# A change to a kernel

A Trainium2 kernel in Tile. Each change is traced through the code before it is run; then its result is given, and at the end why.

## The inputs

From the reference program:

~~~python
D_MODEL = 1024
BATCH = 1
SEQ = 512
DEPTH = 2
GRID_W = 64
CTX_LEN = 256
EPS = 1e-6
N_BRANCH = 4
BRANCH_W = D_MODEL // 2
CHUNK = GRID_W
CONV_W = 4
CONV_LEFT = 2
RG_W = BRANCH_W
RG_BLOCKS = 8
RG_BW = RG_W // RG_BLOCKS
RG_C = 8.0
GLA_H = 4
GLA_DK = BRANCH_W // (2 * GLA_H)
GLA_DV = BRANCH_W // GLA_H
GLA_RANK = 16
GLA_GATE_NORM = 16.0
HG_H = 4
HG_DK = 128
HG_DV = BRANCH_W // HG_H
ML_H = 4
ML_DK = BRANCH_W // ML_H
ML_DV = BRANCH_W // ML_H
N_GROUPS = 4
EXPERTS_PER_GROUP = 4
N_EXPERTS = N_GROUPS * EXPERTS_PER_GROUP
TOP_K = 2
D_EXPERT = D_MODEL // 2
MOE_BLOCK = 128
IN_WIDTH = sum(w for _, w in IN_PARTS)
kernel_name = 'hybrid_bidir_recurrent_hmoe_dit'
~~~

The reference program's inputs, by name, type and shape:

~~~text
x: float32 [1, 512, 1024]
c: float32 [1, 1024]
ctx: float32 [1, 256, 1024]
c_ctx: float32 [1024]
ada_w: float32 [2, 1024, 6144]
ada_b: float32 [2, 6144]
norm_mix_g: float32 [2, 1024]
norm_ffn_g: float32 [2, 1024]
w_in: float32 [2, 1024, 7216]
rg_conv_w: float32 [2, 4, 512]
rg_conv_b: float32 [2, 512]
rg_gate_w: float32 [2, 2, 2, 8, 64, 64]
rg_gate_b: float32 [2, 2, 2, 512]
rg_lambda: float32 [2, 2, 512]
gla_w_lr: float32 [2, 2, 16, 256]
gla_b_lr: float32 [2, 2, 256]
gla_norm_g: float32 [2, 128]
hgrn_lb_logits: float32 [2, 2, 512]
hgrn_norm_g: float32 [2, 128]
ml_conv_w: float32 [2, 4, 1024]
ml_conv_b: float32 [2, 1024]
ml_gate_b: float32 [2, 2, 2, 4]
ml_norm_g: float32 [2, 128]
w_branch: float32 [2, 4, 512, 1024]
w_merge: float32 [2, 1024, 4096]
b_merge: float32 [2, 4096]
w_out: float32 [2, 1024, 1024]
moe_w_group: float32 [2, 1024, 4]
moe_b_group: float32 [2, 4]
moe_w_expert: float32 [2, 1024, 16]
moe_b_expert: float32 [2, 16]
moe_w1: float32 [2, 16, 1024, 512]
moe_w3: float32 [2, 16, 1024, 512]
moe_w2: float32 [2, 16, 512, 1024]
final_norm_g: float32 [1024]
~~~

## The kernel

This version passes the check below. Parts that the changes do not touch are left out, as marked.

~~~python
from contextlib import ExitStack
import concourse.bass as bass
import concourse.tile as tile
from concourse import mybir
F32 = mybir.dt.float32
R32 = mybir.dt.float32r
BF16 = mybir.dt.bfloat16
I32 = mybir.dt.int32
AF = mybir.ActivationFunctionType
A = mybir.AluOpType
AX = mybir.AxisListType
PSUM = bass.MemoryType.PSUM
DRAM = bass.MemoryType.DRAM
ET = mybir.EngineType
D = 1024
KD = 8
NCTX = 256
NLAT = 512
TOK = NCTX + NLAT
NCH = TOK // 128
EPS = 1e-6
NE = 16
DE = 512
TW = 784
WT = 1024
OFF = {}
# ... lines 27 to 33 left out
PACK = (("norm_mix_g", 8), ("rg_conv_w", 16), ("rg_conv_b", 4), ("rg_gate_b", 16), ("rg_lambda", 8),
        ("gla_b_lr", 4), ("gla_norm_g", 1), ("hgrn_norm_g", 1), ("ml_norm_g", 1), ("ml_conv_w", 32),
        ("ml_conv_b", 8), ("norm_ffn_g", 8))
FFN_FIRST = False
class Carve:
    def __init__(self, k):
        self.k, self.cur, self.off = k, None, TW
    def tile(self, shape, dt=F32, name="", tag=None, bufs=1):
        n = 1
        for d in shape[1:]:
            n *= d
        w = n if dt != BF16 else (n + 1) // 2
        if self.off + w > TW:
            self.cur, self.off = self.k.t(), 0
        v = self.cur[: shape[0], self.off : self.off + w]
        self.off += w
        if dt != F32:
            v = v.bitcast(dt)[:, :n]
        if len(shape) == 3:
            v = v.rearrange("p (a b) -> p a b", b=shape[2])
        elif len(shape) == 4:
            v = v.rearrange("p (a b c) -> p a b c", b=shape[2], c=shape[3])
        return v
class Kern:
    def __init__(self, tc, ctx, ins, out):
# ... lines 59 to 64 left out
        self.V, self.S, self.G, self.T = nc.vector, nc.scalar, nc.gpsimd, nc.tensor
        self.cst = ctx.enter_context(tc.tile_pool(name="cst", bufs=1))
        self.wp = ctx.enter_context(tc.tile_pool(name="wp", bufs=1))
        self.dr = ctx.enter_context(tc.tile_pool(name="dr", bufs=1, space=DRAM))
        self.ps = ctx.enter_context(tc.tile_pool(name="ps", bufs=1, space=PSUM))
        self.n = 0
    def nm(self, s):
        self.n += 1
        return f"{s}{self.n}"
    def psum(self, tag):
        bufs = {"mm": 4, "sc": 2, "oo": 2}[tag]
        return self.ps.tile([128, 512], F32, name=self.nm(tag), tag=tag, bufs=bufs)
    def ct(self, shape, dt=F32, name="c"):
        return self.cst.tile(shape, dt, name=self.nm(name))
    def t(self):
        return self.mx.tile([128, TW], F32, name=self.nm("t"), tag="t", bufs=self.t_bufs)
    def tt(self):
        return self.t()[:, :TOK]
    def b24(self, dt=F32):
        return self.bp.tile([128, 8 * TOK], dt, name=self.nm("b"), tag="b24", bufs=3)
    def act(self, out, in_, func, scale=1.0, bias=0.0):
        if isinstance(bias, float) and bias not in (0.0, 1.0):
            bias = self.bias_col(bias)[: out.shape[0]]
        return self.S.activation(out, in_, func, bias=bias, scale=scale)
    def bias_col(self, v):
        if v not in self.bcols:
            c = self.ct([128, 1], name="bc")
            self.G.memset(c, v)
            self.bcols[v] = c
        return self.bcols[v]
    def consts(self):
        G, V = self.G, self.V
        self.bcols = {}
        self.ident = self.ct([128, 128], name="id")
        G.memset(self.ident, 1.0)
        G.affine_select(self.ident, self.ident, [[1, 128]], A.is_equal, 0.0, base=0, channel_multiplier=-1)
        ji = self.ct([128, 128], I32, name="ji")
        jj = self.ct([128, 128], I32, name="jj")
        G.iota(ji, [[1, 128]], base=0, channel_multiplier=0)
        G.iota(jj, [[0, 128]], base=0, channel_multiplier=1)
        V.tensor_tensor(ji, ji, jj, A.bitwise_xor)
        tmp = jj.bitcast(F32)
        self.lvl = {}
        for b in (8, 16, 32, 64):
# ... lines 109 to 111 left out
            V.tensor_tensor(m, m, tmp, A.mult)
            self.lvl[b] = m.bitcast(I32)
        self.dgm = {}
        for b in (8, 16):
            for d in (0, 1):
                m = self.ct([128, 128], name="dg")
                V.tensor_scalar(m, ji, float(b), None, A.is_lt)
                s = 1 if d == 0 else -1
                G.affine_select(m, m, [[s, 128]], A.is_ge, 0.0, base=0, channel_multiplier=-s)
                self.dgm[b, d] = m
        self.big = []
        for d in (0, 1):
            m = self.ct([128, 128], name="bg")
            G.memset(m, 0.0)
            s = 1 if d == 0 else -1
            G.affine_select(m, m, [[s, 128]], A.is_ge, 1e30, base=0, channel_multiplier=-s)
            self.big.append(m)
        self.mk = self.ct([128, TOK + 1], name="mk")
# ... lines 130 to 133 left out
        for d in (0, 1):
            m = self.ct([8, 1], name="sd")
            G.memset(m, 1.0)
            s = -1 if d == 0 else 1
            G.affine_select(m, m, [[0, 1]], A.is_ge, 0.0, base=3 if d == 0 else -4, channel_multiplier=s)
            self.seld.append(m)
    def params(self, l):
        ins, G, V, T = self.ins, self.nc.scalar if l == 0 else self.G, self.V, self.T
        rows = self.ct([128, 128], name="prow")
        P = {}
# ... lines 144 to 169 left out
        P = {k: cols[:, a : a + n] for k, (a, n) in P.items()}
# ... lines 171 to 222 left out
    def rsqrt(self, pool, x, n, scale):
        V = self.V
        w = pool.tile([128, 3, 24], F32, name=self.nm("rs"), tag="rs", bufs=3)
        a, y, z = w[:, 0, :n], w[:, 1, :n], w[:, 2, :n]
        V.tensor_scalar(a, x, scale, EPS, A.mult, A.add)
        V.tensor_scalar(y.bitcast(I32), a.bitcast(I32), 1, None, A.logical_shift_right)
        V.tensor_scalar(y.bitcast(I32), y.bitcast(I32), -1.0, float(0x5F3759DF), A.mult, A.add)
        for _ in range(3):
            V.scalar_tensor_tensor(z, y, -0.5, y, A.mult, A.mult)
            V.tensor_tensor(z, z, a, A.mult)
            V.scalar_tensor_tensor(y, z, 1.5, y, A.add, A.mult)
        return y
    def wt(self, dt=F32):
        return self.wp.tile([128, WT], dt, name=self.nm("w"), tag="w", bufs=9)
    def split(self, raw, eng=None):
        n = raw.shape[1]
        h = self.wt(R32)[:, :n]
        lo = self.wt(R32)[:, :n]
        self.S.copy(h, raw)
        (eng or self.V).tensor_tensor(lo, raw, h.bitcast(F32), A.subtract)
        return h, lo
    def wload(self, src, kt, nc_, eng=None):
        raw = self.wt()[:, : kt * nc_]
        (eng or self.nc.sync).dma_start(raw.rearrange("p (k n) -> p k n", n=nc_), src.rearrange("(k p) n -> p k n", p=128))
        h, lo = self.split(raw)
        return h.rearrange("p (k n) -> p k n", n=nc_), lo.rearrange("p (k n) -> p k n", n=nc_)
    def chunks(self, l):
        return ((0, 256), (256, 512)) if l == 0 else ((256, 512),)
    def proj(self, w, toks, kt=KD, x=None, M=128, c0=0):
        wh, wl = w
        xh, xl = x or self.u
        outs = [self.psum("mm")[:M, :n] for _, n in toks]
        for k in range(kt):
            for i, (a, b) in enumerate(((wh, xh), (wh, xl), (wl, xh))):
                for o, (t0, n) in zip(outs, toks):
                    self.T.matmul(o, a[:, k, c0 : c0 + M], b[:, k, t0 : t0 + n],
                                  start=(k == 0 and i == 0), stop=(k == kt - 1 and i == 2))
        return outs
    ALL = ((0, 256), (256, 512))
    def win(self, l, col, n=128):
        return self.ins["w_in"][l][:, col : col + n]
    def vproj(self, l, col, tiles, aug=False):
        w = [self.wload(self.ins["w_in"][l][512 * i : 512 * i + 512, col : col + 256], 4, 256) for i in (0, 1)]
        uh, ul = self.u
# ... lines 267 to 276 left out
    def evac(self, dst, outs, toks, func=AF.Copy, scale=1.0, bias=0.0, t0=0):
        for o, (a, n) in zip(outs, toks):
            self.act(dst[:, a - t0 : a - t0 + n], o, func, scale=scale, bias=bias)
    def ada_init(self):
        T, V = self.T, self.V
# ... lines 282 to 295 left out
        self.mod = [self.dr.tile([2, 6 * D], F32, name=f"mod{l}") for l in (0, 1)]
    def ada(self, l, P, groups, bias={}):
        for g in groups:
# ... lines 299 to 303 left out
            else:
                b = self.wp.tile([2, 512], F32, name=self.nm("ab"), tag="ab", bufs=2)
                self.G.dma_start(b, self.ins["ada_b"][l][sl].unsqueeze(0).to_broadcast([2, 512]))
            for q in range(4):
                raw = self.wt().rearrange("p (k n) -> p k n", n=512)
                self.nc.sync.dma_start(raw, self.ins["ada_w"][l][256 * q : 256 * q + 256, sl].rearrange("(k p) n -> p k n", p=128))
                for kk in range(2):
                    k = 2 * q + kk
                    self.T.matmul(ps, self.cc[:, k, :], raw[:, kk, :], start=k == 0, stop=k == 7)
            self.V.tensor_tensor(b, ps, b, A.add)
            if part in (0, 1, 3, 4):
# ... lines 315 to 325 left out
            if part == 4:
                gr = self.wp.tile([2, 512], F32, name=self.nm("ab"), tag="ab", bufs=2)
# ... lines 328 to 331 left out
    def modrow(self, dst, l, part, which):
        self.nc.sync.dma_start(dst, self.mod[l][which, part * D : part * D + D].unsqueeze(0).to_broadcast([128, D]))
    def norm_mix(self, l, pool, hget):
        V, S, G, T = self.V, self.S, self.G, self.T
        AB = self.AB[l]
        uh = self.b24(R32).rearrange("p (k t) -> p k t", t=TOK)
        ul = self.b24(R32).rearrange("p (k t) -> p k t", t=TOK)
        st = pool.tile([128, NCH], F32, name=self.nm("ss"), tag="ss", bufs=1)
        for c in range(0, NCH, 2):
            w = 1 if c < 2 else 0
            hs = []
            for j in (c, c + 1):
                h = hget(j)
                junk = pool.tile([128, D], BF16, name=self.nm("jk"), tag="jk", bufs=1)
                S.activation(junk, h, AF.Square, accum_out=st[:, j : j + 1])
                rs = self.rsqrt(pool, st[:, j : j + 1], 1, 1.0 / D)
                S.activation(h, h, AF.Copy, scale=rs)
                hs.append(h)
            ts = slice(c * 128, c * 128 + 256)
            for a in range(0, KD, 2):
                pt = self.psum("mm")
                for i in (0, 1):
                    for j in (0, 1):
                        T.transpose(pt[:, i * 256 + j * 128 : i * 256 + j * 128 + 128], hs[j][:, (a + i) * 128 : (a + i + 1) * 128], self.ident)
                u = pool.tile([128, 512], F32, name=self.nm("u"), tag="g", bufs=3)
                for i in (0, 1):
# ... lines 358 to 367 left out
    def yout(self, y, src, i):
        self.G.dma_start(y[i], src)
    def newy(self, l, br):
        n = TOK - self.chunks(l)[0][0]
        return self.dr.tile([4, 128, n], F32, name=f"y{l}{br}")
    def yload(self, l, y):
        t0 = self.chunks(l)[0][0]
        n = TOK - t0
        v = self.b24(R32).rearrange("p (a k t) -> p a k t", a=2, t=TOK)
        for i in range(4):
            for a, m in self.chunks(l):
                tm = self.mt()[:, :m]
                self.nc.sync.dma_start(tm, y[i][:, a - t0 : a - t0 + m])
                h = v[:, 0, i, a : a + m]
                self.S.copy(h, tm)
                self.V.tensor_tensor(v[:, 1, i, a : a + m], tm, h.bitcast(F32), A.subtract)
        return v[:, 0], v[:, 1]
    def mt(self):
        return self.mx.tile([128, 512], F32, name=self.nm("mt"), tag="mt", bufs=5)
    def rg(self, l, P):
        V, S, G, T = self.V, self.S, self.G, self.T
# ... lines 389 to 419 left out
        def second(f, bd, xb, z):
# ... lines 421 to 423 left out
            for d in (0, 1):
                th = []
                for g in (0, 1):
                    tg = next(pool8)
                    i = (2 * d + g) * 4 + f
                    for a, nn in self.ALL:
                        ps = self.psum("mm")[:, :nn]
                        T.matmul(ps, bd[:, 2 * d + g], xb[:, a : a + nn], start=True, stop=True)
                        self.act(tg[:, a : a + nn], ps, AF.Tanh, scale=0.5, bias=P["hgate_b"][:, i : i + 1])
                    th.append(tg)
# ... lines 434 to 468 left out
    def groups(self, l):
        return ((0, 3), (3, 3)) if l == 0 else ((2, 4),)
    def gscan(self, l, q, kk, cc, sg, bd, heads, vs):
        V, S, G, T = self.V, self.S, self.G, self.T
        ch3 = lambda x: x.rearrange("p (c i) -> p c i", i=128)
        t0 = 0 if l == 0 else 256
        grp = self.groups(l)
        sts = []
        for d in (0, 1):
# ... lines 478 to 483 left out
            dec = self.mx.tile([128, NCH], F32, name=self.nm("dc"), tag="dc", bufs=4)
# ... lines 485 to 493 left out
            for i in range(5):
                c, nx = order[i], order[i + 1]
                ps = self.psum("sc")
                for p0, K, h in heads:
                    T.matmul(ps[p0 : p0 + K, :128], kt[:, c * 128 + p0 : c * 128 + p0 + K], vs[h][:, c * 128 : c * 128 + 128],
                             start=True, stop=True)
                if i == 0:
                    S.copy(st[:, nx * 128 : nx * 128 + 128], ps[:, :128])
# ... lines 502 to 506 left out
        def prod(kx, qx):
            res = []
            for hi, (p0, K, h) in enumerate(heads):
                for c0, n in grp:
                    ps = self.psum("sc")
                    for j in range(n):
                        s = slice((c0 + j) * 128, (c0 + j) * 128 + 128)
                        T.matmul(ps[:, j * 128 : j * 128 + 128], kx[p0 : p0 + K, s], qx[p0 : p0 + K, s], start=True, stop=True)
                    yield hi, c0, n, ch3(ps[:, : n * 128])
        for d in (0, 1):
            B = bd // 2
            w = lambda x: x[:, t0:].rearrange("p (n i) -> p n i", i=bd)
            nb = (TOK - t0) // bd
            x1, x2 = self.tt(), self.tt()
# ... lines 521 to 536 left out
        B = bd
        while B <= 64:
            w = lambda x: x[:, t0:].rearrange("p (n s i) -> p n s i", s=2, i=B)
            nb = (TOK - t0) // (2 * B)
            x1, x2 = self.tt(), self.tt()
# ... lines 542 to 566 left out
        for hi, (p0, K, h) in enumerate(heads):
            o = self.tt()
            os.append(o)
            for c0, n in grp:
                ps = self.psum("oo")
                for j in range(n):
# ... lines 573 to 575 left out
                    rest = [d for d in (0, 1) if c != (0, 1)[d]]
                    T.matmul(po, ss[hi][:, s], vs[h][:, s], start=True, stop=not rest)
                    for d in rest:
                        T.matmul(po, qe[d][p0 : p0 + K, s], sts[d][p0 : p0 + K, s], start=False, stop=d == rest[-1])
                S.copy(o[:, c0 * 128 : (c0 + n) * 128], ps[:, : n * 128])
        return os
    def gate(self, l, gate_col, sig):
        V = self.V
# ... lines 584 to 595 left out
    def finish(self, l, o, hg, gt, y, i):
        V, S, G, T = self.V, self.S, self.G, self.T
# ... lines 598 to 604 left out
        ss = self.mx.tile([128, NCH], F32, name=self.nm("fs"), tag="fs", bufs=2)
# ... lines 606 to 616 left out
    def cumsum(self, dst, src, d, rows=128):
        mk = self.mk[:rows]
        if d == 0:
            self.V.tensor_tensor_scan(dst, mk[:, 0:TOK], src, 0.0, A.mult, A.add)
        else:
            self.V.tensor_tensor_scan(dst[:, ::-1], mk[:, TOK:0:-1], src[:, ::-1], 0.0, A.mult, A.add)
    def small_in(self, l, P):
        V, S, G, T = self.V, self.S, self.G, self.T
        raw = self.wt()
        rv = raw.rearrange("p (k n) -> p k n", n=128)
        G.memset(raw, 0.0)
        for k in range(KD):
            pass
        w = self.ins["w_in"][l]
        tmp = self.mx.tile([128, KD, 16], F32, name=self.nm("tif"), tag="tif", bufs=1)
        self.nc.sync.dma_start(tmp, w[:, OFF["ml_if"] : OFF["ml_if"] + 16].rearrange("(k p) n -> p k n", p=128))
        self.nc.sync.dma_start(rv[:, :, 0:32], w[:, OFF["gla_lr"] : OFF["gla_lr"] + 32].rearrange("(k p) n -> p k n", p=128))
        tv = tmp.rearrange("p k (d g h) -> p k d g h", d=2, g=2)
        for g, base in ((0, 32), (1, 64)):
            for d in (0, 1):
                V.tensor_copy(rv[:, :, base + 4 * d : base + 4 * d + 4], tv[:, :, d, g])
        h, lo = self.split(raw)
        o = self.proj((h.rearrange("p (k n) -> p k n", n=128), lo.rearrange("p (k n) -> p k n", n=128)), self.ALL)
# ... lines 640 to 642 left out
        rp = self.mx
        row = lambda nm: self.tt()[:8]
# ... lines 645 to 662 left out
        mp = self.mx.tile([8, 2, NCH], F32, name=self.nm("mp"), tag="mp", bufs=1)
# ... lines 664 to 673 left out
        rt = self.tt()[:40]
# ... lines 675 to 681 left out
        dm = self.dr.tile([2, 8, TOK], F32, name=f"mlr{l}")
# ... lines 683 to 687 left out
        col = self.mx.tile([128, NCH, 40], F32, name=self.nm("colt"), tag="colt", bufs=1)
        V.tensor_copy(col.rearrange("p c i -> p (c i)"), pt[:, : NCH * 40])
        return lr, col, dm
    def gla(self, l, P, lr):
        V, S, G, T = self.V, self.S, self.G, self.T
# ... lines 693 to 697 left out
        for p in (0, 1):
# ... lines 699 to 705 left out
            for d in (0, 1):
                r, e = self.tt(), self.tt()
                i = 2 * d + p
                for a, n in self.ALL:
                    ps = self.psum("mm")[:, :n]
                    T.matmul(ps, wl[:, d, 128 * p : 128 * p + 128], lr[:, a : a + n], start=True, stop=True)
                    self.act(r[:, a : a + n], ps, AF.Relu, scale=-1.0, bias=P["ngla_b"][:, i : i + 1])
                    self.act(e[:, a : a + n], ps, AF.Abs, bias=P["gla_b_lr"][:, i : i + 1])
# ... lines 714 to 718 left out
            for d in (0, 1):
                V.scalar_tensor_tensor(rr[d], rr[d], 150.0, ee[d], A.min, A.add)
                self.cumsum(ee[d], rr[d], d)
                cc.append(ee[d])
            gt = [self.gate(l, OFF["gla_g"] + 128 * (2 * p + j), False) for j in (0, 1)]
            os = self.gscan(l, q, (k, k), cc, -1.0 / 16.0, 16, ((0, 64, 0), (64, 64, 1)), vs)
            for j in (0, 1):
                self.finish(l, os[j], P["hgla_norm_g"], gt[j], y, 2 * p + j)
            yield y
    def hgrn(self, l, P):
        V, S, G, T = self.V, self.S, self.G, self.T
        y = self.newy(l, 2)
        vs = {}
        for h in range(4):
# ... lines 733 to 756 left out
            for d in (0, 1):
# ... lines 758 to 761 left out
                cc.append(c)
            gt = self.gate(l, OFF["hg_g"] + 128 * h, False)
            (o,) = self.gscan(l, q, kk, cc, 1.0, 8, ((0, 128, h),), vs)
            self.finish(l, o, P["hhgrn_norm_g"], gt, y, h)
            yield y
    def mlstm(self, l, P, col, dm):
        V, S, G, T = self.V, self.S, self.G, self.T
        y = self.newy(l, 3)
        cw, cbias = P["ml_conv_w"], P["ml_conv_b"]
        W = 129
# ... lines 772 to 774 left out
        for h in range(4):
            if h % 2 == 0:
                vs = {}
                for j in (h, h + 1):
                    vs[j] = self.t()[:, : NCH * W]
                    G.memset(vs[j].rearrange("p (c i) -> p c i", i=W)[:, :, 128:129], 1.0)
                self.vproj(l, OFF["ml_v"] + 128 * h, [vs[h], vs[h + 1]], aug=True)
            v = vs[h]
            qk = []
# ... lines 784 to 809 left out
            q, k = qk
            gt = self.gate(l, OFF["ml_o"] + 128 * h, True)
            es, kts, wis = [], [], []
            for d in (0, 1):
# ... lines 814 to 835 left out
            for d in (0, 1):
                st = self.t()[:, : NCH * W]
                order = ((0, 1, 2, 3, 4, 5), (1, 0, 5, 4, 3, 2))[d]
                for i in range(5):
                    c, nx = order[i], order[i + 1]
                    ps = self.psum("sc")[:, :W]
                    T.matmul(ps, kts[d][:, c * 128 : c * 128 + 128], v[:, c * W : c * W + W], start=True, stop=True)
                    dst = st[:, nx * W : nx * W + W]
                    if i == 0:
# ... lines 845 to 851 left out
            for c0, n in grp:
                ps = self.psum("sc")[:, : n * 128]
                for j in range(n):
                    s = slice((c0 + j) * 128, (c0 + j) * 128 + 128)
                    T.matmul(ps[:, j * 128 : j * 128 + 128], k[:, s], q[:, s], start=True, stop=True)
                for d in (0, 1):
                    s = slice(c0 * 128, (c0 + n) * 128)
                    V.tensor_tensor(es[d][:, s], es[d][:, s], ps, A.mult)
            for c0, n in grp:
                for d in (0, 1):
                    po = self.psum("oo")[:, : n * W]
                    for j in range(n):
# ... lines 864 to 866 left out
                        pc = po[:, j * W : j * W + W]
                        T.matmul(pc, es[d][:, s], v[:, c * W : c * W + W], start=True, stop=first)
                        if not first:
                            T.matmul(pc, wis[d][:, s], sts[d][:, c * W : c * W + W], start=False, stop=True)
                    dn = self.mx.tile([128, 4], F32, name=self.nm("dn"), tag="dn", bufs=3)[:, :n]
                    p3 = po.rearrange("p (c i) -> p c i", i=W)
# ... lines 873 to 884 left out
    def merge(self, l, P, br, y, acd, fin):
        V, S, G = self.V, self.S, self.G
# ... lines 887 to 889 left out
        for nt in range(8):
# ... lines 891 to 910 left out
    def outproj(self, l, P, fin, hsrc, hm):
        V, S, G, T = self.V, self.S, self.G, self.T
        c0 = self.chunks(l)[0][0] // 128
        nt = NCH - c0
        ws = (0, 1) if l == 0 else (0,)
        ah = self.b24(R32).rearrange("p (k t) -> p k t", t=TOK)
        al = self.b24(R32).rearrange("p (k t) -> p k t", t=TOK)
        H = self.b24().rearrange("p (c d) -> p c d", d=D)
        for k in range(KD):
# ... lines 920 to 928 left out
        wrs = self.t()[:, :320].rearrange("p (w k n) -> p w k n", w=2, n=20)
        for w in ws:
            V.tensor_tensor(wrs[:, w], wr, self.AF[l][:, w, 0].unsqueeze(2).to_broadcast([128, KD, 20]), A.mult)
        pk = self.psum("sc")
        for w in ws:
            for k in range(KD):
                T.matmul(pk[:, 20 * w : 20 * w + 20], self.AF[l][:, w, 1, k : k + 1].to_broadcast([128, 128]), wr[:, k],
                         start=k == 0, stop=k == KD - 1)
        kc = self.rt.tile([128, 2, 20], F32, name=self.nm("kc"), tag="kc", bufs=1)
        for w in ws:
            V.tensor_tensor(kc[:, w], pk[:, 20 * w : 20 * w + 20], P["moeb"], A.add)
        st = self.rt.tile([128, NCH, 4], F32, name=self.nm("s2"), tag="s2", bufs=1)
        pls = [self.psum("oo")[:20, :n] for _, n in self.chunks(l)]
        jk = self.t()[:, :256]
        for cg in range(4):
            s = slice(256 * cg, 256 * cg + 256)
            g1 = self.t()[:, :512].rearrange("p (w n) -> p w n", w=2)
            for w in ws:
                self.nc.sync.dma_start(g1[:, w], self.mod[l][w, 2 * D + 256 * cg : 2 * D + 256 * cg + 256].unsqueeze(0).to_broadcast([128, 256]))
            w = [self.wload(self.ins["w_out"][l][512 * i : 512 * i + 512, s], 4, 256) for i in (0, 1)]
# ... lines 949 to 975 left out
        rs = self.rt.tile([128, NCH], F32, name=self.nm("rsf"), tag="rsf", bufs=1)
# ... lines 977 to 979 left out
        lg = self.rt.tile([128, nt, 20], F32, name=self.nm("lg"), tag="lg", bufs=1)
# ... lines 981 to 987 left out
    def ffn_rows(self, l):
        rows = {}
        for w in (0, 1) if l == 0 else (0,):
            for part in (4, 3):
                for h in (0, 1):
                    r = self.t()[:, :512]
                    c = part * D + 512 * h
                    self.nc.sync.dma_start(r, self.mod[l][w, c : c + 512].unsqueeze(0).to_broadcast([128, 512]))
                    rows[w, part, h] = r
        return rows
    def norm_ffn(self, l, H, rs, u2d, rows):
        V, G = self.V, self.G
        c0 = self.chunks(l)[0][0] // 128
        for j in range(NCH - c0):
            c = c0 + j
            w = 1 if c < 2 else 0
            u2 = self.wt()
            for h in (0, 1):
                s = slice(512 * h, 512 * h + 512)
                V.scalar_tensor_tensor(u2[:, s], H[:, c, s], rs[:, j : j + 1], rows[w, 4, h], A.mult, A.mult)
                (V if j % 3 == 0 else G).tensor_tensor(u2[:, s], u2[:, s], rows[w, 3, h], A.add)
            self.nc.sync.dma_start(u2d[j * 128 : j * 128 + 128, :], u2)
    def first_max(self, rp, x, nt):
        V = self.V
        m = rp.tile([128, nt], F32, name=self.nm("fm"))
        V.tensor_reduce(m, x, AX.X, A.max)
        oh = rp.tile([128, nt, 4], F32, name=self.nm("oh"))
        V.tensor_tensor(oh, x, m.unsqueeze(2).to_broadcast([128, nt, 4]), A.is_equal)
        V.tensor_tensor(oh, oh, self.w4.unsqueeze(1).to_broadcast([128, nt, 4]), A.mult)
        k = rp.tile([128, nt], F32, name=self.nm("fk"))
        V.tensor_reduce(k, oh, AX.X, A.max)
        V.tensor_tensor(oh, oh, k.unsqueeze(2).to_broadcast([128, nt, 4]), A.is_equal)
        return m, oh
    def route(self, l, lg):
        V, S, G, T = self.V, self.S, self.G, self.T
        rp = Carve(self)
        nt = NCH - self.chunks(l)[0][0] // 128
        base = self.chunks(l)[0][0]
        NS = 2 if l == 0 else 0
        NO = 12 if l == 0 else 8
        NB = NE + NS + NO
        n2 = 2 * nt
        io = dict(allow_small_or_imprecise_dtypes=True)
        self.w4 = rp.tile([128, 4], F32, name=self.nm("w4"))
        G.iota(self.w4, [[-1, 4]], base=4, channel_multiplier=0, **io)
        one = rp.tile([128, 128], BF16, name=self.nm("one"))
        G.memset(one, 1.0)
        ls = rp.tile([128, 128], BF16, name=self.nm("ls"))
        G.affine_select(ls, one, [[1, 128]], A.is_gt, 0.0, base=0, channel_multiplier=-1)
        eid = rp.tile([128, 16], F32, name=self.nm("eid"))
        G.iota(eid, [[1, 16]], base=0, channel_multiplier=0, **io)
        ir = rp.tile([128, 128], F32, name=self.nm("ir"))
        G.iota(ir, [[1, 128]], base=0, channel_multiplier=0, **io)
        val = rp.tile([128, 2, n2], F32, name=self.nm("val"))
        for c in (0, 1):
            G.iota(val[:, 0, c * nt : c * nt + nt], [[128, nt]], base=0, channel_multiplier=1, **io)
        onesr = rp.tile([128, 16], F32, name=self.nm("onr"))
        V.memset(onesr, 1.0)
        gmax, ohg = self.first_max(rp, lg[:, :, 0:4], nt)
        t44 = rp.tile([128, nt, 4, 4], F32, name=self.nm("t44"))
        V.tensor_tensor(t44, lg[:, :, 4:20].rearrange("p j (g e) -> p j g e", e=4), ohg.unsqueeze(3).to_broadcast([128, nt, 4, 4]), A.mult)
        ein = rp.tile([128, nt, 4], F32, name=self.nm("ein"))
        V.tensor_reduce(ein, t44.rearrange("p j g e -> p j e g"), AX.X, A.add)
        m1, oh1 = self.first_max(rp, ein, nt)
        e2 = rp.tile([128, nt, 4], F32, name=self.nm("e2"))
        V.scalar_tensor_tensor(e2, oh1, -1e30, ein, A.mult, A.add)
        m2, oh2 = self.first_max(rp, e2, nt)
        OH = rp.tile([128, 2, nt, 16], F32, name=self.nm("OH"))
# ... lines 1056 to 1058 left out
        O = rp.tile([128, nt, 16], BF16, name=self.nm("O"))
        V.tensor_tensor(O, OH[:, 0], OH[:, 1], A.add)
        of = O.rearrange("p c i -> p (c i)")
# ... lines 1062 to 1064 left out
        pr = self.psum("oo")[:, : nt * 16]
        T.matmul(pr, ls, of, start=True, stop=nt == 1)
        for j in range(1, nt):
            T.matmul(pr[:, j * 16 :], one, of[:, : (nt - j) * 16], start=False, stop=j == nt - 1)
        ci = rp.tile([128, 16], I32, name=self.nm("ci"))
        V.tensor_scalar(ci, pc, -1.0, None, A.add)
        ov = rp.tile([128, 16], I32, name=self.nm("ov"))
        V.tensor_scalar(ov, ci, 7, None, A.arith_shift_right)
        ri = rp.tile([128, nt * 16], I32, name=self.nm("ri"))
        V.tensor_copy(ri, pr)
        bi_ = rp.tile([128, nt * 16], I32, name=self.nm("bi"))
# ... lines 1076 to 1079 left out
        ovf = rp.tile([128, 16], F32, name=self.nm("ovf"))
        if NS:
            c2 = rp.tile([128, 16], F32, name=self.nm("c2"))
# ... lines 1083 to 1085 left out
            cmp = rp.tile([128, 16, 16], F32, name=self.nm("cmp"))
            V.tensor_tensor(cmp, c2.unsqueeze(2).to_broadcast([128, 16, 16]), c2.unsqueeze(1).to_broadcast([128, 16, 16]), A.is_gt)
            pos = rp.tile([128, 16], F32, name=self.nm("pos"))
            V.tensor_reduce(pos, cmp, AX.X, A.add)
            top = rp.tile([128, 16], F32, name=self.nm("top"))
            V.tensor_scalar(top, pos, 13.5, None, A.is_gt)
            V.tensor_tensor(ovf, ov, top, A.subtract)
            V.tensor_scalar(ovf, ovf, 0.0, None, A.max)
        else:
            pos = eid
            V.tensor_scalar(ovf, ov, 0.0, None, A.max)
        inc = rp.tile([128, 16], F32, name=self.nm("inc"))
        V.tensor_tensor_scan(inc, onesr, ovf, 0.0, A.mult, A.add)
        exc = rp.tile([128, 16], F32, name=self.nm("exc"))
        V.tensor_tensor(exc, inc, ovf, A.subtract)
        bc = lambda x: x.unsqueeze(1).to_broadcast([128, nt, 16])
        df = rp.tile([128, 16], F32, name=self.nm("df"))
        V.scalar_tensor_tensor(df, exc, NE + NS - 1.0, pos, A.add, A.subtract)
        if NS:
            V.tensor_tensor(df, df, top, A.subtract)
        sb = rp.tile([128, nt, 16], F32, name=self.nm("sb"))
        V.tensor_tensor(sb, blk, bc(df), A.add)
        V.scalar_tensor_tensor(sb, blk, 0.0, sb, A.is_gt, A.mult)
        if NS:
            t4 = rp.tile([128, nt, 16], F32, name=self.nm("t4"))
            V.scalar_tensor_tensor(t4, blk, 1.0, bc(top), A.is_equal, A.mult)
            t5 = rp.tile([128, nt, 16], F32, name=self.nm("t5"))
# ... lines 1113 to 1116 left out
        bk = rp.tile([128, n2], F32, name=self.nm("bk"))
        rr = rp.tile([128, n2], F32, name=self.nm("rr"))
        t6 = rp.tile([128, n2, 16], F32, name=self.nm("t6"))
        b4 = lambda x: x.unsqueeze(1).to_broadcast([128, 2, nt, 16])
        for x, dst in ((sb, bk), (rm, rr)):
            V.tensor_tensor(t6.rearrange("p (c j) e -> p c j e", c=2), OH, b4(x), A.mult)
            V.tensor_reduce(dst, t6, AX.X, A.add)
        o1 = []
        for c in (0, 1):
            o = rp.tile([128, nt, 128], F32, name=self.nm("o1"))
            V.tensor_tensor(o, ir.unsqueeze(1).to_broadcast([128, nt, 128]), rr[:, c * nt : c * nt + nt].unsqueeze(2).to_broadcast([128, nt, 128]), A.is_equal)
            o1 += [o[:, j] for j in range(nt)]
        o2 = [rp.tile([128, n2, NB], F32, name=self.nm("o2")) for _ in range(3)]
        V.tensor_tensor(o2[2], ir[:, :NB].unsqueeze(1).to_broadcast([128, n2, NB]), bk.unsqueeze(2).to_broadcast([128, n2, NB]), A.is_equal)
        V.tensor_tensor(o2[0], o2[2], val[:, 0].unsqueeze(2).to_broadcast([128, n2, NB]), A.mult)
        ti = self.rt.tile([128, NB], I32, name=self.nm("ti"))
        ws = self.rt.tile([128, NB], F32, name=self.nm("ws"))
        def table(i, dst):
            pk = self.psum("oo")[:, :NB]
            for q in range(n2):
                T.matmul(pk, o1[q], o2[i][:, q], start=q == 0, stop=q == n2 - 1)
            V.tensor_copy(dst, pk)
        table(0, ti)
        slot = self.rt.tile([128, 2, nt], I32, name=self.nm("slot"))
        V.scalar_tensor_tensor(slot.rearrange("p c j -> p (c j)"), bk, 128.0, rr, A.mult, A.add)
        pe = None
        if NS:
            pq = rp.tile([1, 16, 16], F32, name=self.nm("pq"))
            V.tensor_tensor(pq, pos[0:1].unsqueeze(1).to_broadcast([1, 16, 16]), eid[0:1].unsqueeze(2).to_broadcast([1, 16, 16]), A.is_equal)
            V.tensor_tensor(pq, pq, eid[0:1].unsqueeze(1).to_broadcast([1, 16, 16]), A.mult)
            pf = rp.tile([1, 16], F32, name=self.nm("pf"))
            V.tensor_reduce(pf, pq, AX.X, A.add)
            pe = self.rt.tile([1, 16], I32, name=self.nm("pe"))
            V.tensor_copy(pe, pf)
        ex = rp.tile([128, nt, 4], F32, name=self.nm("ex"))
        V.tensor_tensor(ex, lg[:, :, 0:4], gmax.unsqueeze(2).to_broadcast([128, nt, 4]), A.subtract)
        S.activation(ex, ex, AF.Exp)
        pg = rp.tile([128, nt], F32, name=self.nm("pg"))
        V.tensor_reduce(pg, ex, AX.X, A.add)
        V.reciprocal(pg, pg)
        V.tensor_tensor(m2, m2, m1, A.subtract)
        S.activation(m2, m2, AF.Exp)
        V.tensor_scalar(m1, m2, 1.0, None, A.add)
        V.reciprocal(m1, m1)
        V.tensor_tensor(val[:, 1, :nt], m1, pg, A.mult)
        V.tensor_tensor(val[:, 1, nt:], val[:, 1, :nt], m2, A.mult)
        V.tensor_tensor(o2[1], o2[2], val[:, 1].unsqueeze(2).to_broadcast([128, n2, NB]), A.mult)
        table(1, ws)
        bi = rp.tile([1, 16], F32, name=self.nm("bi"))
        eo = rp.tile([1, NO + 1], F32, name=self.nm("eo"))
        V.memset(eo, 0.0)
        g1 = rp.tile([1, 16], F32, name=self.nm("g1"))
        for b in range(NO):
            V.tensor_scalar(bi, exc[0:1], float(b), None, A.is_le)
            V.scalar_tensor_tensor(g1, inc[0:1], float(b), bi, A.is_gt, A.mult)
            V.tensor_tensor(g1, g1, eid[0:1], A.mult)
            V.tensor_reduce(eo[:, b : b + 1], g1, AX.X, A.add)
        V.tensor_copy(eo[:, NO : NO + 1], inc[0:1, 15:16])
        ei = self.rt.tile([1, NO + 1], I32, name=self.nm("ei"))
        V.tensor_copy(ei, eo)
        return dict(ws=ws, slot=slot, ti=ti, ei=ei, pe=pe, nt=nt, NO=NO, NS=NS, base=base)
    def half(self):
        self.hi += 1
        if self.hi % 4 == 3:
            return self.hp.tile([128, 8 * TOK], F32, name=self.nm("hx"), tag="hx", bufs=1)
        return self.b24()
    def eload(self, l, e):
        ins = self.ins
        if isinstance(e, int):
            w1, w3, w2 = ins["moe_w1"][l, e], ins["moe_w3"][l, e], ins["moe_w2"][l, e]
        else:
            w1, w3, w2 = (ins[k][l, bass.ds(e, 1)].rearrange("o a b -> (o a) b") for k in ("moe_w1", "moe_w3", "moe_w2"))
        hs = []
        w2 = w2.rearrange("(p k) n -> p k n", k=4)
        for i, w in enumerate((w1, w3)):
            h = self.half()
            self.nc.sync.dma_start(h[:, :4096].rearrange("p (k n) -> p k n", n=512), w.rearrange("(p k) n -> p k n", k=8))
            self.nc.sync.dma_start(h[:, 4096:].rearrange("p (k n) -> p k n", n=1024), w2[:, 2 * i : 2 * i + 2])
            hs.append(h)
        return hs
    def resident(self, hs):
        def get(i):
            m, q = (i // 4, i % 4) if i < 8 else ((i - 8) // 2, 4 + i % 2)
            self.sp += 1
            return self.split(hs[m][:, q * WT : q * WT + WT], eng=self.G if self.sp % 3 == 0 else self.V)
        return get
    def streamed(self, l, e):
        ws = [self.ins[k][l, bass.ds(e, 1)].rearrange("o a b -> (o a) b") for k in ("moe_w1", "moe_w3", "moe_w2")]
        def get(i):
            raw = self.wt()
            if i < 8:
                src = ws[i // 4].rearrange("(p k) n -> p k n", k=8)[:, 2 * (i % 4) : 2 * (i % 4) + 2]
            else:
                src = ws[2].rearrange("(p k) n -> p k n", k=4)[:, i - 8 : i - 7]
            self.nc.sync.dma_start(raw.rearrange("p (k n) -> p k n", n=src.shape[2]), src)
            return self.split(raw)
        return get
    def xprep(self, idx, u2d):
        V, S, T = self.V, self.S, self.T
        mp = self.mp
        x = mp.tile([128, D], F32, name=self.nm("x"), tag="x", bufs=2)
        self.G.indirect_dma_start(out=x, out_offset=None, in_=u2d, in_offset=bass.IndirectOffsetOnAxis(ap=idx, axis=0))
        xh = mp.tile([128, KD, 128], R32, name=self.nm("xh"), tag="xh", bufs=2)
        xl = mp.tile([128, KD, 128], R32, name=self.nm("xl"), tag="xl", bufs=2)
        xv = x.rearrange("t (p k) -> t k p", k=KD)
        for a in (0, 1):
            pt = self.psum("sc")
            for j in range(4):
                T.transpose(pt[:, j * 128 : j * 128 + 128], xv[:, 4 * a + j], self.ident)
            dh = xh[:, 4 * a : 4 * a + 4].rearrange("p k t -> p (k t)")
            S.copy(dh, pt)
            V.tensor_tensor(xl[:, 4 * a : 4 * a + 4].rearrange("p k t -> p (k t)"), pt, dh.bitcast(F32), A.subtract)
        return xh, xl
    def mlp(self, xs, wcol, get, ydst):
        V, S, T = self.V, self.S, self.T
        mp = self.mp
        xh, xl = xs
        hp = []
        for m in (0, 1):
            ps = self.psum("mm")
            for q in range(4):
                wh, wl = (z.rearrange("p (k n) -> p k n", n=512) for z in get(4 * m + q))
                for kk in range(2):
                    k = 2 * q + kk
                    for i, (a, b) in enumerate(((xh, wh), (xl, wh), (xh, wl))):
                        T.matmul(ps, a[:, k], b[:, kk], start=(k == 0 and i == 0), stop=(k == 7 and i == 2))
            hp.append(ps)
        g = mp.tile([128, 512], F32, name=self.nm("g"), tag="g", bufs=3)
        S.activation(g, hp[0], AF.Tanh, scale=0.5)
        V.scalar_tensor_tensor(g, g, 1.0, hp[0], A.add, A.mult)
        V.scalar_tensor_tensor(g, g, 0.5, hp[1], A.mult, A.mult)
        pt = self.psum("sc")
        gv = g.rearrange("t (p k) -> t k p", k=4)
        for j in range(4):
            T.transpose(pt[:, j * 128 : j * 128 + 128], gv[:, j], self.ident)
        hh = mp.tile([128, 4, 128], R32, name=self.nm("hh"), tag="hh", bufs=2)
        hl = mp.tile([128, 4, 128], R32, name=self.nm("hl"), tag="hl", bufs=2)
        f = lambda z: z.rearrange("p k t -> p (k t)")
        S.copy(f(hh), pt)
        V.tensor_tensor(f(hl), pt, f(hh).bitcast(F32), A.subtract)
        py = [self.psum("oo"), self.psum("oo")]
        for k in range(4):
            wh, wl = get(8 + k)
            for i, (a, b) in enumerate(((hh, wh), (hl, wh), (hh, wl))):
                for e in (0, 1):
                    T.matmul(py[e], a[:, k], b[:, 512 * e : 512 * e + 512], start=(k == 0 and i == 0), stop=(k == 3 and i == 2))
        yo = mp.tile([128, D], F32, name=self.nm("yo"), tag="yo", bufs=2)
        for e in (0, 1):
            s = slice(512 * e, 512 * e + 512)
            if self.g2 is None:
                S.activation(yo[:, s], py[e], AF.Copy, scale=wcol)
            else:
                V.scalar_tensor_tensor(yo[:, s], py[e], wcol, self.g2[:, s], A.mult, A.mult)
        self.nc.scalar.dma_start(ydst, yo)
    def moe(self, l, rt, pre, u2d, yd):
        tc, nc = self.tc, self.nc
        NS, NO, ei, ti, ws = rt["NS"], rt["NO"], rt["ei"], rt["ti"], rt["ws"]
        row = lambda b: yd[128 * b : 128 * b + 128, :]
        self.g2 = None
        if l == 1:
            self.g2 = self.mp.tile([128, D], F32, name="g2l")
            self.modrow(self.g2, l, 5, 0)
        xs = self.xprep(ti[:, 0:1], u2d)
        nov = nc.values_load(ei[:, NO : NO + 1], min_val=0, max_val=NO)
        with tc.If(nov > 0):
            with tc.For_i(0, nov, 1) as b:
                eb = nc.values_load(ei[:, bass.ds(b, 1)], engines=[ET.SP], min_val=0, max_val=NE - 1)
                ix = self.mp.tile([128, 1], I32, name=self.nm("ix"), tag="ix", bufs=1)
                wx = self.mp.tile([128, 1], F32, name=self.nm("wx"), tag="wx", bufs=1)
                self.V.tensor_copy(ix, ti[:, bass.ds(b + (NE + NS), 1)])
                self.V.tensor_copy(wx, ws[:, bass.ds(b + (NE + NS), 1)])
                self.mlp(self.xprep(ix, u2d), wx, self.streamed(l, eb), yd[bass.ds(128 * (b + (NE + NS)), 128), :])
        for s in range(NE):
            if s < len(pre):
                hs = pre[s]
            elif NS and s > 1:
                hs = self.eload(l, nc.values_load(rt["pe"][:, s : s + 1], engines=[ET.SP], min_val=0, max_val=NE - 1))
            else:
                hs = self.eload(l, s)
            for b in (s, s + NS) if s >= NE - NS and NS else (s,):
                x = xs if b == 0 else self.xprep(ti[:, b : b + 1], u2d)
                self.mlp(x, ws[:, b : b + 1], self.resident(hs), row(b))
    def combine(self, l, rt, yd, hm, pool):
        V, S, G = self.V, self.S, self.G
        c0 = rt["base"] // 128
        g2 = {}
        for w in (0, 1) if l == 0 else ():
            g2[w] = self.wt()
            self.modrow(g2[w], l, 5, w)
        H = self.b24().rearrange("p (c d) -> p c d", d=D)
        for j in range(rt["nt"]):
            self.nc.sync.dma_start(H[:, j], hm[(c0 + j) * 128 : (c0 + j) * 128 + 128, :])
        def get(j):
            ys = []
            for k in (0, 1):
                yt = pool.tile([128, D], F32, name=self.nm("yt"), tag=("x", "yo")[k], bufs=2)
                G.indirect_dma_start(out=yt, out_offset=None, in_=yd,
                                     in_offset=bass.IndirectOffsetOnAxis(ap=rt["slot"][:, k, j : j + 1], axis=0))
                ys.append(yt)
            h = H[:, j]
            if l == 0:
                V.tensor_tensor(ys[1], ys[1], ys[0], A.add)
                G.tensor_tensor(ys[1], ys[1], g2[1 if c0 + j < 2 else 0], A.mult)
            else:
                (G if j % 2 else V).tensor_tensor(ys[1], ys[1], ys[0], A.add)
            V.tensor_tensor(h, h, ys[1], A.add)
            return h
        return get
    def run(self):
        tc, ins = self.tc, self.ins
        self.hi = self.sp = 0
        self.rt = self.ctx.enter_context(tc.tile_pool(name="rt", bufs=1))
        self.bp = self.ctx.enter_context(tc.tile_pool(name="bp", bufs=1))
        self.consts()
        P = [None, None]
        u2d = [self.dr.tile([n, D], F32, name=f"u2d{l}") for l, n in enumerate((TOK, NLAT))]
        hm = [self.dr.tile([TOK, D], F32, name=f"hm{l}") for l in (0, 1)]
        h1 = self.dr.tile([TOK, D], F32, name="h1")
        yd = [self.dr.tile([128 * n, D], F32, name=f"yd{l}") for l, n in enumerate((NE + 14, NE + 8))]
        def hsrc(c, dst):
            src = ins["ctx"][0][c * 128 : c * 128 + 128] if c < 2 else ins["x"][0][(c - 2) * 128 : (c - 1) * 128]
            self.nc.scalar.dma_start(dst, src)
        def hsrc1(c, dst):
            self.nc.scalar.dma_start(dst, h1[c * 128 : c * 128 + 128, :])
        with tc.tile_pool(name="np", bufs=1) as pool:
            self.ada_init()
            bias = {}
            for g in range(4):
                bias[g] = pool.tile([2, 512], F32, name=f"ab{g}")
                self.nc.scalar.dma_start(bias[g], ins["ada_b"][0][g * 512 : g * 512 + 512].unsqueeze(0).to_broadcast([2, 512]))
            P[0] = self.params(0)
            X = self.b24().rearrange("p (c d) -> p c d", d=D)
            for c in range(NCH):
                hsrc(c, X[:, c])
            self.ada(0, P[0], range(0, 4), bias)
            self.norm_mix(0, pool, lambda c: X[:, c])
        for l in (0, 1):
            with tc.tile_pool(name=f"mx{l}", bufs=1) as self.mx:
                self.t_bufs = 21
                n = TOK - self.chunks(l)[0][0]
                acd = [self.dr.tile([8, 128, n], F32, name=f"ac{l}{i}") for i in range(3)]
# ... lines 1358 to 1364 left out
                if l == 0:
                    self.ada(1, P[1], range(0, 4))
                a, b = (NE + 2, NE + 14) if l == 0 else (NE, NE + 8)
                for br, gen in ((1, self.gla(l, P[l], lr)), (2, self.hgrn(l, P[l])), (3, self.mlstm(l, P[l], col, dm))):
                    mg = self.merge(l, P[l], br - 1, y, acd, fin)
# ... lines 1370 to 1373 left out
                    if br == 1:
                        zt = self.t()[:, :256]
                        self.G.memset(zt, 0.0)
                        self.G.dma_start(yd[l][128 * a : 128 * b, :].rearrange("(p n) (q d) -> p (n q) d", p=128, d=256),
                                         zt.unsqueeze(1).to_broadcast([128, (b - a) * 4, 256]))
                list(self.merge(l, P[l], 3, y, acd, fin))
                rows = self.ffn_rows(l)
                H, rs, lg = self.outproj(l, P[l], fin, hsrc if l == 0 else hsrc1, hm[l])
                self.hi = 0
                pre = [self.eload(l, 0)]
                if FFN_FIRST:
                    self.norm_ffn(l, H, rs, u2d[l], rows)
                rt = self.route(l, lg)
                if not FFN_FIRST:
                    self.norm_ffn(l, H, rs, u2d[l], rows)
            with tc.tile_pool(name=f"hp{l}", bufs=1) as self.hp:
                pre.append(self.eload(l, 1))
                with tc.tile_pool(name=f"mp{l}", bufs=1) as self.mp:
                    self.moe(l, rt, pre, u2d[l], yd[l])
                    get = self.combine(l, rt, yd[l], hm[l], self.mp)
                    if l == 0:
                        def hget(c):
                            h = get(c)
                            self.nc.sync.dma_start(h1[c * 128 : c * 128 + 128, :], h)
                            return h
                        self.norm_mix(1, self.mp, hget)
                    else:
                        fg = self.mp.tile([128, D], F32, name="fg", tag="xl", bufs=2)
                        self.nc.sync.dma_start(fg, ins["final_norm_g"].unsqueeze(0).to_broadcast([128, D]))
                        ss = self.mp.tile([128, 4], F32, name="fss")
                        for j in range(4):
                            h = get(j)
                            jk = self.mp.tile([128, D], BF16, name=self.nm("jk"), tag="jk", bufs=1)
                            self.S.activation(jk, h, AF.Square, accum_out=ss[:, j : j + 1])
                            rs = self.rsqrt(self.mp, ss[:, j : j + 1], 1, 1.0 / D)
                            self.V.scalar_tensor_tensor(h, h, rs, fg, A.mult, A.mult)
                            self.nc.sync.dma_start(self.out[0][j * 128 : j * 128 + 128, :], h)
def kernel(**inputs):
    import numpy as np
    import concourse.bacc as bacc
    from concourse.bass_utils import run_bass_kernel_spmd
    arrs = {k: np.ascontiguousarray(v) for k, v in inputs.items()}
    nc = bacc.Bacc("TRN2", target_bir_lowering=False, num_devices=1)
    ins = {k: nc.dram_tensor(f"in_{k}", v.shape, mybir.dt.from_np(v.dtype), kind="ExternalInput").ap() for k, v in arrs.items()}
    out = nc.dram_tensor("out_y", (1, NLAT, D), F32, kind="ExternalOutput").ap()
    with tile.TileContext(nc) as tc, ExitStack() as ctx:
        Kern(tc, ctx, ins, out).run()
    r = run_bass_kernel_spmd(nc, [{f"in_{k}": v for k, v in arrs.items()}], core_ids=[0])
    return r.results[0]["out_y"]
~~~

## The check

Each version is built for the chip and then run in the instruction-level simulator with its race detector on. The run must end, and the outputs must be finite and agree with the reference within bounds. A version can fail by a data race, a semaphore race, a deadlock, NaN or inf, wrong values, a read of memory that it has not written, or a refusal by the build. The simulator fills memory that was never written with NaN and refuses most reads of bytes that still belong to an earlier tile. Tile gives a tile its slot at its first write; tiles of one tag take their slots in the order in which the code first writes them, while other ready work may be reordered; a deadlock over slots is found when the kernel is built.

## Change 1, to the kernel above

~~~diff
--- before.py
+++ after.py
@@ -1096,6 +1096,8 @@
             V.tensor_scalar(ovf, ov, 0.0, None, A.max)
         inc = rp.tile([128, 16], F32, name=self.nm("inc"))
         V.tensor_tensor_scan(inc, onesr, ovf, 0.0, A.mult, A.add)
+        nv = self.rt.tile([1, 1], I32, name=self.nm("nv"))
+        V.tensor_copy(nv, inc[0:1, 15:16])
         exc = rp.tile([128, 16], F32, name=self.nm("exc"))
         V.tensor_tensor(exc, inc, ovf, A.subtract)
         bc = lambda x: x.unsqueeze(1).to_broadcast([128, nt, 16])
@@ -1163,7 +1165,7 @@
         V.tensor_tensor(o2[1], o2[2], val[:, 1].unsqueeze(2).to_broadcast([128, n2, NB]), A.mult)
         table(1, ws)
         bi = rp.tile([1, 16], F32, name=self.nm("bi"))
-        eo = rp.tile([1, NO + 1], F32, name=self.nm("eo"))
+        eo = rp.tile([1, NO], F32, name=self.nm("eo"))
         V.memset(eo, 0.0)
         g1 = rp.tile([1, 16], F32, name=self.nm("g1"))
         for b in range(NO):
@@ -1171,10 +1173,9 @@
             V.scalar_tensor_tensor(g1, inc[0:1], float(b), bi, A.is_gt, A.mult)
             V.tensor_tensor(g1, g1, eid[0:1], A.mult)
             V.tensor_reduce(eo[:, b : b + 1], g1, AX.X, A.add)
-        V.tensor_copy(eo[:, NO : NO + 1], inc[0:1, 15:16])
-        ei = self.rt.tile([1, NO + 1], I32, name=self.nm("ei"))
+        ei = self.rt.tile([1, NO], I32, name=self.nm("ei"))
         V.tensor_copy(ei, eo)
-        return dict(ws=ws, slot=slot, ti=ti, ei=ei, pe=pe, nt=nt, NO=NO, NS=NS, base=base)
+        return dict(ws=ws, slot=slot, ti=ti, ei=ei, nv=nv, pe=pe, nt=nt, NO=NO, NS=NS, base=base)
     def half(self):
         self.hi += 1
         if self.hi % 4 == 3:
@@ -1194,8 +1195,10 @@
             self.nc.sync.dma_start(h[:, 4096:].rearrange("p (k n) -> p k n", n=1024), w2[:, 2 * i : 2 * i + 2])
             hs.append(h)
         return hs
-    def resident(self, hs):
+    def resident(self, hs, done={}):
         def get(i):
+            if i in done:
+                return done[i]
             m, q = (i // 4, i % 4) if i < 8 else ((i - 8) // 2, 4 + i % 2)
             self.sp += 1
             return self.split(hs[m][:, q * WT : q * WT + WT], eng=self.G if self.sp % 3 == 0 else self.V)
@@ -1214,7 +1217,7 @@
     def xprep(self, idx, u2d):
         V, S, T = self.V, self.S, self.T
         mp = self.mp
-        x = mp.tile([128, D], F32, name=self.nm("x"), tag="x", bufs=2)
+        x = self.wt()
         self.G.indirect_dma_start(out=x, out_offset=None, in_=u2d, in_offset=bass.IndirectOffsetOnAxis(ap=idx, axis=0))
         xh = mp.tile([128, KD, 128], R32, name=self.nm("xh"), tag="xh", bufs=2)
         xl = mp.tile([128, KD, 128], R32, name=self.nm("xl"), tag="xl", bufs=2)
@@ -1277,7 +1280,9 @@
             self.g2 = self.mp.tile([128, D], F32, name="g2l")
             self.modrow(self.g2, l, 5, 0)
         xs = self.xprep(ti[:, 0:1], u2d)
-        nov = nc.values_load(ei[:, NO : NO + 1], min_val=0, max_val=NO)
+        get = self.resident(pre[0])
+        done = {i: get(i) for i in range(2)}
+        nov = nc.values_load(rt["nv"], min_val=0, max_val=NO)
         with tc.If(nov > 0):
             with tc.For_i(0, nov, 1) as b:
                 eb = nc.values_load(ei[:, bass.ds(b, 1)], engines=[ET.SP], min_val=0, max_val=NE - 1)
@@ -1295,7 +1300,7 @@
                 hs = self.eload(l, s)
             for b in (s, s + NS) if s >= NE - NS and NS else (s,):
                 x = xs if b == 0 else self.xprep(ti[:, b : b + 1], u2d)
-                self.mlp(x, ws[:, b : b + 1], self.resident(hs), row(b))
+                self.mlp(x, ws[:, b : b + 1], self.resident(hs, done if b == 0 else {}), row(b))
     def combine(self, l, rt, yd, hm, pool):
         V, S, G = self.V, self.S, self.G
         c0 = rt["base"] // 128
@@ -1309,7 +1314,7 @@
         def get(j):
             ys = []
             for k in (0, 1):
-                yt = pool.tile([128, D], F32, name=self.nm("yt"), tag=("x", "yo")[k], bufs=2)
+                yt = pool.tile([128, D], F32, name=self.nm("yt"), tag=("y0", "yo")[k], bufs=2)
                 G.indirect_dma_start(out=yt, out_offset=None, in_=yd,
                                      in_offset=bass.IndirectOffsetOnAxis(ap=rt["slot"][:, k, j : j + 1], axis=0))
                 ys.append(yt)
~~~

### Trace

1. Hunks in order.
 - `route`: new `nv` [1,1] I32 in pool `rt`, written from `inc[0:1, 15:16]` right after the scan.
 - `eo`, a `Carve` piece, goes from NO+1 to NO columns.
 - The copy into column NO goes; `ei` becomes [1, NO]; the dict gains `nv`.
 - `resident` takes `done` and returns stored pairs.
 - `xprep`: `x` moves from pool `mp` tag "x" (2 buffers) to `self.wt()`, pool `wp` tag "w" (9 slots of 4 KiB).
 - `moe`: two pairs are split before the branch, so four "w" tiles are held; `nov` is loaded from `nv`.
 - The block loop passes `done` for b == 0.
 - `combine`: tag "x" becomes "y0".

2. `nv`. The writer is `V.tensor_copy(nv, inc[0:1, 15:16])`, after `V.tensor_tensor_scan(inc, ...)`. Both are VectorE; a same-engine read after write needs a wait, and Tile tracks this through the tile `inc`. Input F32 and output I32 are both in SBUF at partition 0, legal for VectorE. The value is the total of overflow blocks, a whole number, and is what the old `eo[:, NO:NO+1]` held before its conversion in `V.tensor_copy(ei, eo)`. The first read is `nc.values_load(rt["nv"], ...)`, under the returned name.

3. Does a whole tile suit the register load, where a slice stood before? Whole tiles are used as access patterns elsewhere: `IndirectOffsetOnAxis(ap=ix, axis=0)`, `raw.shape[1]` in `split(raw)` called on a bare `self.wt()`. The shape [1,1] is the shape of the old slice. Nothing printed sets them apart.

4. `ei` without its last column. Who read column NO? Only the old `nov` line, now replaced. The remaining read is `ei[:, bass.ds(b, 1)]` with b from `For_i(0, nov, 1)` and `max_val=NO`. Would a bound derived for b reach NO and exceed the tile? At l = 0 NO = 12 and `ti` has NB = 16 + 2 + 12 = 30 columns, read at b + 18, which also fits only for b ≤ 11. At l = 1 NO = 8, NB = 24, offset 16: b ≤ 7. So the bound already has to be NO - 1, and `ei` with NO columns holds b = 0, a middle 5 and the last 11. Columns 0..NO-1 of `eo` are all written by `V.memset(eo, 0.0)` and then the reductions, before `V.tensor_copy(ei, eo)`.

5. The branch count is now ready before `ei`, `ws` and the second table. Does the loop read `ei` or `ws` too early? `values_load(ei[...])` on SP and `tensor_copy(wx, ws[...])` are traced reads of tiles written earlier in the code, so Tile adds their own waits. The old order through `nov` was not the only cover.

6. `done` values. `get = self.resident(pre[0])` uses an empty default, which nothing mutates. For i = 0 and 1, m = 0, q = 0, 1: `hs[0][:, 0:1024]` and `hs[0][:, 1024:2048]`. At s = 0, `hs = pre[0]`, and `mlp` asks `get(4 * m + q)` for 0 and 1: the same halves. `get(2)` to `get(11)` split as before. No other block has b == 0: l = 0 gives second blocks 16 and 17 only for s = 14, 15. The counter `sp` takes 1, 2 early and continues at 3, since `streamed` does not touch it; with 18 blocks of 12 splits l = 0 ends at 216, so l = 1 starts 217, 218, both on VectorE. The sequence of engine choices is unchanged.

7. Slots of "w". Order before the branch: `x` for block 0, h0, lo0, h1, lo1. `x` is freed after its eight transposes, leaving four of nine held until the block 0 matmuls, which stand after the loop. In the loop: one slot for `x`, then raw, h, lo for each of 12 gets. Can it starve? Five slots are free. First get: raw, h, lo take three while `x` may hold one, four in all. Later gets: raw is freed after the subtract, h and lo after their matmuls, so at least one whole get of three always fits. Last get, i = 11: again three.

8. If slots were handed out as a strict ring, the loop's 1 + 36 tiles would come round to h0, which is freed only after the loop, and that would be a cycle. Tile allocates from a free pool, so a held slot is passed over and the next freed one is used. The ring suspicion does not stand.

9. After the loop, block 0: two gets come from `done` and their tiles are freed in `mlp` by the k = 0..3 matmuls, then ten gets of two tiles with five slots free at the least. Block 1: `x` comes after all of block 0's tiles in code order; it is freed by PE transposes that need "sc" banks, themselves freed by copies out in the same code order. A middle block 7 and the last block 17 need one plus two. No wait points forward in that order.

10. Could the branch lose ordering for the held pairs? PE reads them after the loop; their writers, ACT copy and VectorE subtract, precede the branch. `xs` (ACT and VectorE writes, held over the branch, read after it) has the same pattern, and Tile owns the waits on both paths. The loop does not write these four slots because they are not released.

11. `x` as a "w" tile. [128, 1024] F32 equals [128, D]; the gather fills all 1024 columns on all 128 partitions, and `xv` covers p = 128, k = 8. The gather is from GpSimd, F32 to F32. The transposes read F32 with the F32 `ident`. A slot reused from an R32 tile waits on that tile's release, so no stale bytes are read.

12. `pre[0]` sits in b24 slots loaded before `route`; the early splits read the `sync` DMA's bytes with a tracked dependency. The halves stay alive through block 0 as before. Split output is R32 through `S.copy(h, raw)`, unchanged.

13. Space. `mp` loses "x", 2 × 4096 bytes, and gains "y0", 2 × 4096. `wp` is unchanged. `rt` gains one tiny tile in each `route` call; `ei` shrinks. Constants are partly left out, so the full total cannot be formed; the growth is some tens of bytes. In `Carve`, `eo` shrinks and only `g1` follows, so no further "t" tile is caused.

14. `combine`: "y0" has two buffers and each `get(j)` writes one, read by the add into `ys[1]`. Previously that slot waited on `xprep` readers; now it has its own slots and needs no such wait. The gather from `yd` still follows the writes of `yd`. At l = 0 `g2` takes two "w" slots after the experts release theirs. `fg` still uses "xl", untouched.

15. Weighing: no step ended in a fault. The riskiest new access is the four "w" tiles held over the branch and loop; five free slots against a need of four close it, with `done if b == 0` giving the reads that release them. The remaining doubts are the builder's handling of held slots inside the loop and a few bytes in `rt`. The forecast is that the version passes.

Verdict before the run: it passes the check (chance of passing: 87 in 100).

### Result

The version deadlocked.

~~~text
DeadlockException: Deadlock detected!
Tile ab2817_16461 (needed by I-16462, InstDMACopy from kernel.py::306) is waiting for a slot of tag 'ab' of pool 'wp' (bufs=2); all of that tag's slots are held by ab2774_16253, ab2780_16274.
Tile w1914_12291 (needed by I-12264, BassTileConditionalBlock from kernel.py::1286) is waiting for a slot of tag 'w' of pool 'wp' (bufs=9); only 4 of that tag's slots are held (by w1908_12242, w1909_12243, w1910_12246, w1911_12247), but this control-flow block can't start until as many are free as its body uses.
If the tiles on a line above must be live at the same time, raise bufs= for their tag or give some of them another tag.
  line 1424, in kernel: with tile.TileContext(nc) as tc, ExitStack() as ctx:
~~~

## Trying a fix

The message's second line says that the conditional block, line 1286, cannot start: four "w" slots are held by w1908 to w1911, which are h and lo of `done = {i: get(i) for i in range(2)}`. Their reads stand in block 0, behind the block. This block can't start until as many "w" slots are free as its body uses. This body writes 1 + 12 * 3 = 37 "w" tiles, w1914 being its `x`, so it likely spreads over all nine, and five are free. The wait on ab2817 is numbered later and likely follows from this one. The held tiles must leave "w" without 16 KiB of new space. "y0" has two idle 4 KiB slots; "yo" has one spare and "g" two spare of 2 KiB beside the body's one each. `xs` already leaves "xh" and "xl" so.

~~~diff
--- before.py
+++ after.py
@@ -1239,9 +1239,9 @@
             ps = self.psum("mm")
             for q in range(4):
-                wh, wl = (z.rearrange("p (k n) -> p k n", n=512) for z in get(4 * m + q))
+                wh, wl = (z if isinstance(z, list) else [z[:, :512], z[:, 512:]] for z in get(4 * m + q))
                 for kk in range(2):
                     k = 2 * q + kk
                     for i, (a, b) in enumerate(((xh, wh), (xl, wh), (xh, wl))):
-                        T.matmul(ps, a[:, k], b[:, kk], start=(k == 0 and i == 0), stop=(k == 7 and i == 2))
+                        T.matmul(ps, a[:, k], b[kk], start=(k == 0 and i == 0), stop=(k == 7 and i == 2))
             hp.append(ps)
         g = mp.tile([128, 512], F32, name=self.nm("g"), tag="g", bufs=3)
@@ -1281,6 +1281,19 @@
             self.modrow(self.g2, l, 5, 0)
         xs = self.xprep(ti[:, 0:1], u2d)
-        get = self.resident(pre[0])
-        done = {i: get(i) for i in range(2)}
+        done = {}
+        for i in (0, 1):
+            raw = pre[0][0][:, i * WT : i * WT + WT]
+            h = self.mp.tile([128, WT], R32, name=self.nm("dh"), tag="y0", bufs=2)
+            self.S.copy(h, raw)
+            if i == 0:
+                z = self.mp.tile([128, WT], R32, name=self.nm("dl"), tag="yo", bufs=2)
+                lo = [z[:, :512], z[:, 512:]]
+            else:
+                lo = [self.mp.tile([128, 512], R32, name=self.nm("dl"), tag="g", bufs=3) for _ in (0, 1)]
+            for j in (0, 1):
+                s = slice(512 * j, 512 * j + 512)
+                self.V.tensor_tensor(lo[j], raw[:, s], h[:, s].bitcast(F32), A.subtract)
+            done[i] = (h, lo)
+        self.sp += 2
         nov = nc.values_load(rt["nv"], min_val=0, max_val=NO)
         with tc.If(nov > 0):
~~~

No "w" tile stays held at the branch, so all nine slots can come free. The body writes one "yo" and one "g" tile and finds one slot of each free; "y0" is not used in it. Slot sizes and counts stay, so no space is added. Block 0 reads the same values through half-width slices and releases them before its own `g` and `yo`. The risk left is how the builder counts "yo" and "g" for the nested blocks. Chance of passing: 86 in 100.

The patched version passed the check.

The pass confirms that emptying "w" of the four held tiles cures the fault; the patched version was not run on a chip. Both early pairs stay. Given up is slack: until block 0's first matmuls they hold both "y0" slots, one of two "yo" and two of three "g". The block asked for more than the five free slots; exactly how many stays unproven, as does the reading of the "ab" line, a guess resting partly on left-out lines of `ada`.

## Why change 1 failed

The rule comes from Tile's scheduling: everything inside an `If` is one discrete unit, and the slots that tiles first written in its body use must be free at entry; here the tiles of `done`, read only behind the block, stay held across it. Before the change no "w" tile was held there: nothing was split ahead of the block, and block 0's early `x` sat in pool `mp`.

On a chip. The build stops while the instructions are being ordered, so no program exists and nothing reaches a chip.

The trace in hindsight. Steps 7 and 8 went wrong. Step 7 counted the peak inside the loop, "so at least one whole get of three always fits", and step 8 closed with "a held slot is passed over and the next freed one is used". Neither counted the slots that must be free before the block can start. Step 15's "five free slots against a need of four" repeats the error.

The printed code showed the shape: `done` is filled before `with tc.If(nov > 0):`, read only in the later `self.resident(hs, done if b == 0 else {})`, and the body uses the same "w" tag through `streamed` and `xprep`. That a block can't start until as many slots are free as its body uses is what the message prints; the exact number is not printed.

Step 10 compared the held pairs with `xs`; its `xh` and `xl` sit in tags of 2 buffers, where one held tile of each leaves the body the one slot it uses. That comparison covered ordering, not slots. The patched version gives the pairs that same shape in "yo" and "g".

To carry over. When a change keeps tiles live across a Tile `If` or loop block, count the slots of each tag left free at its entry against the slots that the whole body uses, not against a peak of live tiles worked out inside it. The count cannot exceed the tag's slots: the first version's body wrote 36 "w" tiles and was built with nine slots. A body that writes at least as many tiles of a tag as the tag has slots may need them all. Tiles read only after the block are safer in a tag that the body does not use, or in one with enough slots for both.
